# A change to a kernel

A Trainium2 kernel in Tile. Each change is traced through the code before it is run; then its result is given, and at the end why.

## The inputs

From the reference program:

~~~python
D_MODEL = 2048
BATCH = 1
SEQ = 512
DEPTH = 2
N_MIXERS = 2
NORM_EPS = 1e-6
GLA_HEADS = 4
GLA_QK = D_MODEL // 2
GLA_V = D_MODEL
GLA_DK = GLA_QK // GLA_HEADS
GLA_DV = GLA_V // GLA_HEADS
GLA_GATE_RANK = 16
GLA_GATE_TAU = 16.0
GLA_CHUNK = 64
GLA_IN = 2 * GLA_QK + 2 * GLA_V + GLA_GATE_RANK
MLA_HEADS = 16
MLA_Q_RANK = 512
MLA_KV_RANK = 512
MLA_NOPE = 128
MLA_ROPE = 64
MLA_V = 128
MLA_WIDTH = MLA_HEADS * MLA_V
MLA_IN = MLA_Q_RANK + MLA_KV_RANK + MLA_ROPE + MLA_WIDTH
ROPE_THETA = 10000.0
Q_BLOCK = 128
kernel_name = "hybrid_gla_mla_sandwich"
_drawn_inputs = setup_inputs
def setup_inputs(seed: int = 0) -> dict:
    key = jax.random.key(seed)
    ks = jax.random.split(key, 16)
    def w(k, shape):
        return jax.random.normal(k, shape, jnp.float32) * (shape[0] ** -0.5)
    def gain(k, n):
        return 1.0 + 0.05 * jax.random.normal(k, (n,), jnp.float32)
    x = jax.random.normal(ks[0], (BATCH, SEQ, D_MODEL), jnp.float32)
    positions = jnp.broadcast_to(jnp.arange(SEQ, dtype=jnp.int32)[None, :], (BATCH, SEQ))
    return {
        "x": x,
        "positions": positions,
        "l0_pre_norm": gain(ks[1], D_MODEL),
        "l0_gla_w_in": w(ks[2], (D_MODEL, GLA_IN)),
        "l0_gla_w_gk2": w(ks[3], (GLA_GATE_RANK, GLA_QK)),
        "l0_gla_b_gk": 0.1 * jax.random.normal(ks[4], (GLA_QK,), jnp.float32),
        "l0_gla_g_onorm": gain(ks[5], GLA_DV),
        "l0_gla_w_out": w(ks[6], (GLA_V, D_MODEL)),
        "l0_post_norm": gain(ks[7], D_MODEL),
        "l1_pre_norm": gain(ks[8], D_MODEL),
        "l1_mla_w_in": w(ks[9], (D_MODEL, MLA_IN)),
        "l1_mla_g_qa": gain(ks[10], MLA_Q_RANK),
        "l1_mla_w_qb": w(ks[11], (MLA_Q_RANK, MLA_HEADS * (MLA_NOPE + MLA_ROPE))),
        "l1_mla_g_kva": gain(ks[12], MLA_KV_RANK),
        "l1_mla_w_kvb": w(ks[13], (MLA_KV_RANK, MLA_HEADS * (MLA_NOPE + MLA_V))),
        "l1_mla_w_out": w(ks[14], (MLA_WIDTH, D_MODEL)),
        "l1_post_norm": gain(ks[15], D_MODEL),
    }
def setup_inputs(seed=0):
    import zlib
    import numpy as np
    out = dict(_drawn_inputs(seed))
    spreads = {}
    factors = {}
    for name, (base, spread) in spreads.items():
        noise = np.random.default_rng([zlib.crc32(name.encode()), seed]).standard_normal(out[name].shape)
        drawn = base * np.exp(spread * noise) if base else spread * noise
        out[name] = __import__('jax').numpy.asarray(drawn.astype(out[name].dtype))
    for name, factor in factors.items():
        out[name] = (out[name] * factor).astype(out[name].dtype)
    return out
~~~

## The kernel

This version passes the check below. Parts that the changes do not touch are left out, as marked.

~~~python
import math
import numpy as np
import concourse.bass as bass
from concourse import mybir
DT = mybir.dt
F32 = DT.float32
FR = DT.float32r
I32 = DT.int32
U8 = DT.uint8
BF16 = DT.bfloat16
AF = mybir.ActivationFunctionType
ALU = mybir.AluOpType
AX = mybir.AxisListType
P = 128
S = 512
D = 2048
ST = S // P
KT = D // P
EPS = 1e-6
GH = 4
GDK = 256
GDV = 512
GCH = 64
NCH = S // GCH
GRANK = 16
TAU = 16.0
MH = 16
NOPE = 128
ROPE = 64
# ... lines 30 to 32 left out
GQ0, GK0, GV0, GG0, GL0 = 0, 1024, 2048, 4096, 6144
# ... lines 34 to 36 left out
LN_EXP_SET = 6
MAGIC = 1.5 * 2.0 ** 23
def _parts(value, bits):
    out, rest = [], value
    for b in bits:
        e = math.floor(math.log2(abs(rest))) - b + 1
        part = math.floor(rest / 2.0 ** e) * 2.0 ** e
        out.append(part)
        rest -= part
    out.append(float(np.float32(rest)))
    return out
class Trunk:
    def __init__(self, tc, a):
        self.tc, self.nc, self.a = tc, tc.nc, a
    def slot(self, tag, shape, dtype, name):
        return self.sl.tile(shape, dtype, tag=tag, name=name)
    def tmp(self, shape, dtype, name):
        return self.sl.tile(shape, dtype, tag="tmp", name=name, bufs=6)
# ... lines 55 to 60 stand in the diff
        o = 0
        for c0, n in segs:
            nc.sync.dma_start(
# ... lines 64 to 71 stand in the diff
    def mm3(self, out, lh, ll, rh, rl, start, stop):
        t = self.nc.tensor
        t.matmul(out, lh, rh, start=start, stop=False)
        t.matmul(out, ll, rh, start=False, stop=False)
        t.matmul(out, lh, rl, start=False, stop=stop)
    def block_t(self, w, segs, hi, lo, nk, evac):
        nt = sum(n for _, n in segs) // P
        ps = [self.acc(f"acc{t}") for t in range(nt)]
        for k0 in range(0, nk, 2):
            wh, wl = self.chunk(w, k0, 2, segs)
            for t in range(nt):
                c = slice(t * P, (t + 1) * P)
                for kk in range(2):
                    k = k0 + kk
                    self.mm3(ps[t], wh[:, kk, c], wl[:, kk, c], hi[:, k, :], lo[:, k, :],
# ... lines 87 to 120 stand in the diff
    def total(self, parts, name):
        t = self.st.tile([P, 1], F32, tag="ssq", name=name, bufs=4)
        self.nc.vector.tensor_reduce(t, parts, axis=AX.X, op=ALU.add)
        return t
    def build(self):
        tc, a = self.tc, self.a
        from contextlib import ExitStack
        with ExitStack() as ctx:
            pool = lambda name, **k: ctx.enter_context(tc.tile_pool(name=name, **k))
            self.cp = pool("const", bufs=1)
            self.st = pool("stat", bufs=1)
            self.wp = pool("w", bufs=1)
            self.sl = pool("slots", bufs=1)
            self.dr = pool("dr", bufs=1, space=bass.MemoryType.DRAM)
            self.psm = pool("ps_mm", bufs=4, space=bass.MemoryType.PSUM)
            self.pss = pool("ps_sc", bufs=2, space=bass.MemoryType.PSUM)
            self.pst = pool("ps_t", bufs=2, space=bass.MemoryType.PSUM)
# ... lines 138 to 144 stand in the diff
                                lambda k: (self.act_hi[:, k, :], self.act_lo[:, k, :]),
                                self.between)
# ... lines 147 to 196 stand in the diff
        k = self.tmp([P, P], F32, "k")
        v.tensor_copy(ang, posi)
        v.tensor_scalar(ang, ang, invf, None, ALU.mult)
        for mult, bits in ((4096.0, (7, 7, 7, 7)), (1.0, (11, 11))):
            v.tensor_scalar(k, ang, 1.0 / (2.0 * math.pi * mult), MAGIC, ALU.mult, ALU.add)
            v.tensor_scalar(k, k, MAGIC, None, ALU.subtract)
            for part in _parts(2.0 * math.pi * mult, bits):
                v.scalar_tensor_tensor(ang, k, -part, ang, ALU.mult, ALU.add)
        lim = float(np.nextafter(np.float32(math.pi), np.float32(0)))
        sn = self.tmp([P, P], F32, "sn")
        v.tensor_scalar(sn, ang, lim, -lim, ALU.min, ALU.max)
        cs = self.tmp([P, P], F32, "cs")
        v.scalar_tensor_tensor(cs, sn, -1.0, sn, ALU.mult, ALU.max)
        v.tensor_scalar(cs, cs, -1.0, math.pi / 2, ALU.mult, ALU.add)
# ... lines 211 to 218 stand in the diff
        for i, t in enumerate((cs, nsn, sn)):
            nc.gpsimd.dma_start(self.trigd[i].rearrange("b f n -> (b f) n"), t)
    def rows_to_act(self, s, xrow, rstd, gains):
        nc = self.nc
        cols = slice(s * P, (s + 1) * P)
        for g in range(4):
            xn = self.tmp([P, 512], F32, "xn")
            nc.vector.scalar_tensor_tensor(xn, xrow[:, g * 512:(g + 1) * 512], rstd, gains[g],
                                           ALU.mult, ALU.mult)
            pt = self.pst.tile([P, 512], F32, tag="pt", name="xn_t")
            for j in range(4):
                nc.tensor.transpose(pt[:, j * P:(j + 1) * P], xn[:, j * P:(j + 1) * P], self.ident)
# ... lines 231 to 258 stand in the diff
            self.qk_block(h)
            if h:
                ps = [self.acc(f"v_acc{s}") for s in range(ST)]
                self.v_begin()
                self.block_s(w, GV0 + h * GDV, 512, 0, ps, hi, lo, KT, evac=self.v_evac)
            else:
                self.gate_block(h)
            self.scores(h)
            if h + 1 < GH:
                self.decays(h + 1)
            self.values(h)
        for h in range(GH):
            for vt in range(4):
                k = h * 4 + vt
                nc.scalar.copy(hi[:, k, :], self.sg[h][:, vt, :])
                nc.vector.tensor_tensor(lo[:, k, :], self.sg[h][:, vt, :],
                                        hi[:, k, :].bitcast(F32), ALU.subtract)
    def v_begin(self):
        self.vh = [self.slot(f"b{s}", [P, GDV], FR, f"v_hi{s}") for s in range(ST)]
        self.vl = [self.slot(f"b{4 + s}", [P, GDV], FR, f"v_lo{s}") for s in range(ST)]
# ... lines 279 to 316 stand in the diff
            nc.scalar.activation(t, t, AF.Ln, bias=1.0)
            b = self.tmp([P, S], F32, "b")
# ... lines 319 to 363 stand in the diff
        nc = self.nc
        g = self.tmp([P, 512], F32, "gate")
        nc.vector.tensor_scalar(g, ps, -85.0, None, ALU.max)
        nc.scalar.activation(out, g, AF.Exp, scale=-1.0)
        nc.scalar.activation(out, out, AF.Ln, bias=1.0)
        nc.scalar.activation(out, out, AF.Exp, scale=-1.0)
        nc.vector.tensor_tensor(out, out, g, ALU.mult)
    def gate_block(self, h):
        self.sg[h] = self.slot(f"g{h}", [P, 4, S], F32, f"sg{h}")
        self.block_t(self.a["l0_gla_w_in"], [(GG0 + h * GDV, GDV)], self.act_hi, self.act_lo, KT,
# ... lines 374 to 388 stand in the diff
        pa = self.pss.tile([P, 512], F32, tag="sc", name="a_diag")
# ... lines 390 to 419 stand in the diff
        nc, v, te = self.nc, self.nc.vector, self.nc.tensor
        at = lambda t, j: (t[0], t[1], t[2][:, 0:256], t[2][:, 256:384])[j]
        sg = self.sg[h]
        ssq = self.tmp([P, S], F32, "o_ssq")
        for vt in range(4):
            c = slice(vt * P, (vt + 1) * P)
            po = self.pst.tile([P, 512], F32, tag="pt", name="o_t")
            for j in range(ST):
                self.mm3(po[:, j * P:], self.vh[j][:, c], self.vl[j][:, c], at(self.at_h, j),
                         at(self.at_l, j), j == 0, j == ST - 1)
            if vt == 0:
                nc.scalar.activation(ssq, po, AF.Square)
            else:
                sq = self.tmp([P, S], F32, "o_sq")
                nc.scalar.activation(sq, po, AF.Square)
                v.tensor_tensor(ssq, ssq, sq, ALU.add)
            v.tensor_tensor(sg[:, vt, :], po, sg[:, vt, :], ALU.mult)
        pn = self.pst.tile([P, 512], F32, tag="pt", name="o_norm")
        te.matmul(pn, self.ones, ssq, start=True, stop=True)
        r = self.tmp([P, S], F32, "o_rstd")
        nc.scalar.activation(r, pn, AF.Ln, scale=1.0 / GDV, bias=self.eps)
        nc.scalar.activation(r, r, AF.Exp, scale=-0.5)
        for vt in range(4):
            g = self.gcol[:, R_GON + vt:R_GON + vt + 1]
            v.scalar_tensor_tensor(sg[:, vt, :], sg[:, vt, :], g, r, ALU.mult, ALU.mult)
    def out_proj(self, w, gpost, y_of, then):
# ... lines 446 to 451 left out
        hi, lo = Part(0), Part(1)
        gp = [self.gain_slots(f"b{16 + i}") for i in range(4)]
        for i in range(4):
            nc.gpsimd.dma_start(gp[i], gpost[None, i * 512:(i + 1) * 512].to_broadcast([P, 512]))
        self.yo = [None] * ST
        parts = [self.st.tile([P, 5], F32, tag=f"yparts{s}", name=f"yparts{s}") for s in range(ST)]
        def evac(i, c0, n, off):
            def f(s, ps):
                if self.yo[s] is None:
                    self.yo[s] = self.slot(f"g{s}", [P, D], F32, f"yo{s}")
                self.sumsq(ps[:, off:off + n], parts[s][:, i:i + 1])
                b = c0 // 512
                v.tensor_tensor(self.yo[s][:, c0:c0 + n], ps[:, off:off + n],
                                gp[b][:, c0 - b * 512:c0 - b * 512 + n], ALU.mult)
                if i == 4:
                    then(s, self.yo[s], self.rstd_of(self.total(parts[s], "y_ssq"), D, "y_rstd"))
            return f
        for i in range(3):
            ps = [self.acc(f"yo_acc{s}") for s in range(ST)]
            self.block_s(w, i * 512, 512, 0, ps, hi, lo, KT, evac=evac(i, i * 512, 512, 0))
        ps = [self.acc(f"yo_acc{s}") for s in range(ST)]
        self.block_s(w, 1536, 256, 0, ps, hi, lo, KT, evac=evac(3, 1536, 256, 0))
        self.block_s(w, 1792, 256, 256, ps, hi, lo, KT, evac=evac(4, 1792, 256, 256), resident=True)
    def gain_slots(self, tag):
        return self.slot(tag, [P, 512], F32, "gain")
    def between(self, s, yo, rstd):
        nc, v, a = self.nc, self.nc.vector, self.a
        if s == 0:
            self.gpre = [self.slot(f"b{20 + i}", [P, 512], F32, f"gpre{i}") for i in range(4)]
            for i in range(4):
                nc.gpsimd.dma_start(self.gpre[i],
                                    a["l1_pre_norm"][None, i * 512:(i + 1) * 512].to_broadcast([P, 512]))
        r = slice(s * P, (s + 1) * P)
        parts = self.st.tile([P, 4], F32, tag="parts", name="parts", bufs=2)
        for g in range(4):
            c = slice(g * 512, (g + 1) * 512)
            xo = self.slot(f"b{(s * 4 + g) % 8}", [P, 512], F32, "xo")
            nc.gpsimd.dma_start(xo, a["x"][0, r, c])
            v.scalar_tensor_tensor(yo[:, c], yo[:, c], rstd, xo, ALU.mult, ALU.add)
            self.sumsq(yo[:, c], parts[:, g:g + 1])
        nc.sync.dma_start(self.x1d[r, :], yo)
        r1 = self.rstd_of(self.total(parts, "x1_ssq"), D, "x1_rstd")
        self.rows_to_act(s, yo, r1, self.gpre)
    def finish(self, s, yo, rstd):
        nc, v, a = self.nc, self.nc.vector, self.a
        r = slice(s * P, (s + 1) * P)
        for g in range(4):
            c = slice(g * 512, (g + 1) * 512)
            xo = self.tmp([P, 512], F32, "xo")
            nc.gpsimd.dma_start(xo, self.x1d[r, c])
            v.scalar_tensor_tensor(yo[:, c], yo[:, c], rstd, xo, ALU.mult, ALU.add)
            nc.sync.dma_start(a["out"][0, r, c], yo[:, c])
    def mla(self):
        nc, a = self.nc, self.a
        w = a["l1_mla_w_in"]
        hi, lo = self.act_hi, self.act_lo
        cq = self.latent_begin(0, "cq")
        ps = [self.acc(f"cq_acc{s}") for s in range(ST)]
        self.block_s(w, MQ0, 256, 0, ps, hi, lo, KT, resident=True)
# ... lines 511 to 513 left out
        ps = [self.acc(f"ckv_acc{s}") for s in range(ST)]
        self.block_s(w, MKV0, 512, 0, ps, hi, lo, KT, evac=self.latent_evac)
# ... lines 516 to 530 left out
        for h in range(MH):
            if h < 1:
                th, tl = self.slot("b24", [P, S], FR, "y_hi"), self.slot("b25", [P, S], FR, "y_lo")
            elif h < 9:
                th = self.slot(f"b{2 * h - 2}", [P, S], FR, "y_hi")
                tl = self.slot(f"b{2 * h - 1}", [P, S], FR, "y_lo")
            elif h < 10:
                th, tl = self.slot("b22", [P, S], FR, "y_hi"), self.slot("b23", [P, S], FR, "y_lo")
            else:
                th, tl = hi[:, h - 10, :], lo[:, h - 10, :]
# ... lines 541 to 548 left out
    def latent_evac(self, s, ps):
        ssq = self.st.tile([P, 1], F32, tag="ssq", name="lat_ssq", bufs=4)
# ... lines 551 to 555 left out
    def latent_end(self, dst, row):
        nc = self.nc
        for k in range(RK):
            pt = self.pst.tile([P, 512], F32, tag="pt", name="lat_t")
# ... lines 560 to 566 left out
    def key_rope(self):
# ... lines 568 to 576 left out
        ps = self.acc("kr_acc")
        for c in range(2):
            raw = self.wp.tile([P, 8, ROPE], F32, tag="raw", name="kr_raw", bufs=3)
            nc.sync.dma_start(raw, a["l1_mla_w_in"][c * 8 * P:(c + 1) * 8 * P, MR0:MR0 + ROPE]
                              .rearrange("(k p) n -> p k n", p=P))
            wt = self.wp.tile([P, 8, 2 * ROPE], FR, tag="w_hi", name="kr_w", bufs=4)
# ... lines 583 to 608 left out
    def pair_chunk(self, w, c0, hd, cut, k0):
        nc = self.nc
        raw = self.wp.tile([P, 2, 2 * hd], F32, tag="raw", name="pw_raw", bufs=3)
# ... lines 612 to 616 left out
        hi = self.wp.tile([P, 2, 2 * hd], FR, tag="w_hi", name="pw_hi", bufs=4)
        lo = self.wp.tile([P, 2, 2 * hd], FR, tag="w_lo", name="pw_lo", bufs=4)
# ... lines 619 to 621 left out
    def project(self, p):
# ... lines 623 to 635 left out
        ps = [self.acc(f"q_acc{i}") for i in range(3)]
        ch = [self.pair_chunk(a["l1_mla_w_qb"], p * 2 * (NOPE + ROPE), NOPE + ROPE, NOPE, k0)
              for k0 in (0, 2)]
        for i in (2, 0, 1):
            c = slice(i * P, (i + 1) * P)
            for k in range(RK):
                wh, wl = ch[k // 2]
                self.mm3(ps[i], wh[:, k % 2, c], wl[:, k % 2, c], self.cq[0][k], self.cq[1][k],
# ... lines 644 to 646 left out
            else:
                sw = self.tmp([P, S], F32, "qr_sw")
                for g in range(4):
                    nc.scalar.copy(sw[32 * g:32 * g + 32], ps[i][32 * (g ^ 1):32 * (g ^ 1) + 32, :])
                t = self.tmp([P, S], F32, "qr_t")
                v.tensor_tensor(t, ps[i], self.cos, ALU.mult)
                v.tensor_tensor(sw, sw, self.sin, ALU.mult)
                v.tensor_tensor(t, t, sw, ALU.add)
                A, B = slice(0, ROPE), slice(ROPE, P)
                nc.scalar.copy(qr[0][A], t[A])
                v.tensor_tensor(qr[0][B], t[A], qr[0][A].bitcast(F32), ALU.subtract)
                nc.scalar.copy(qr[1][B], t[B])
                v.tensor_tensor(qr[1][A], t[B], qr[1][B].bitcast(F32), ALU.subtract)
        ch = [self.pair_chunk(a["l1_mla_w_kvb"], p * 4 * NOPE, 2 * NOPE, NOPE, k0) for k0 in (0, 2)]
        for i in range(2):
            pk = self.acc(f"k_acc{i}")
            c = slice(i * P, (i + 1) * P)
            for k in range(RK):
                wh, wl = ch[k // 2]
                self.mm3(pk, wh[:, k % 2, c], wl[:, k % 2, c], self.ckv[0][k], self.ckv[1][k],
                         k == 0, k == RK - 1)
            self.split_from(pk, *kn[i])
        for s2 in range(2):
            pv = self.acc(f"v_acc{s2}")
            for i in range(2):
                r = slice((s2 * 2 + i) * P, (s2 * 2 + i + 1) * P)
                for k in range(RK):
                    wh, wl = ch[k // 2]
                    self.mm3(pv[:, i * 256:(i + 1) * 256], self.ckv[0][k][:, r], self.ckv[1][k][:, r],
                             wh[:, k % 2, 256:512], wl[:, k % 2, 256:512], k == 0, k == RK - 1)
            self.split_from(pv, ah[:, b + 4 + s2, :], al[:, b + 4 + s2, :])
    def attend(self, p):
        nc, v, te = self.nc, self.nc.vector, self.nc.tensor
        qn, kn, vv, qr = self.pairs[p]
        for hh in range(2):
            h = 2 * p + hh
            probs = []
            for i in range(ST):
                n = (i + 1) * P
                r = slice(i * P, n)
                sc = self.pss.tile([P, 512], F32, tag="sc", name="sc")
                self.mm3(sc[:, 0:n], qn[hh][0][:, r], qn[hh][1][:, r], kn[hh][0][:, 0:n],
                         kn[hh][1][:, 0:n], True, False)
                te.matmul(sc[:, 0:n], qr[hh][:, r], self.krh[:, 0:n], start=False, stop=False)
                te.matmul(sc[:, 0:n], qr[hh][:, r], self.krl[:, 0:n], start=False, stop=True)
                v.copy_predicated(sc[:, r], self.m_future, self.big)
                m = self.st.tile([P, 1], F32, tag="mx", name="mx", bufs=4)
                v.tensor_reduce(m, sc[:, 0:n], axis=AX.X, op=ALU.max)
                nm = self.st.tile([P, 1], F32, tag="nmx", name="nmx", bufs=4)
                v.tensor_scalar(nm, m, -SCALE, None, ALU.mult)
                pr = self.tmp([P, S], F32, "pr")
                sm = self.st.tile([P, 1], F32, tag="sm", name="sm", bufs=4)
                nc.scalar.activation(pr[:, 0:n], sc[:, 0:n], AF.Exp, scale=SCALE, bias=nm, accum_out=sm)
                rs = self.st.tile([P, 1], F32, tag="rs", name="rs", bufs=4)
                v.reciprocal(rs, sm)
                v.tensor_scalar(pr[:, 0:n], pr[:, 0:n], rs, None, ALU.mult)
                probs.append(pr)
            th = [self.slot(f"b{16 + i}", [P, n], FR, f"pt_h{i}") for i, n in enumerate((512, 384, 384))]
            tl = [self.slot(f"b{19 + i}", [P, n], FR, f"pt_l{i}") for i, n in enumerate((512, 384, 384))]
            for g, js in enumerate(((0,), (1,), (2, 3))):
                pt = self.pst.tile([P, 512], F32, tag="pt", name="pt")
                o = 0
                for j in js:
                    for i in range(j, ST):
                        te.transpose(pt[:, o:o + P], probs[i][:, j * P:(j + 1) * P], self.ident)
                        o += P
                self.split_from(pt[:, 0:o], th[g], tl[g])
            at = lambda t, j: (t[0], t[1], t[2][:, 0:256], t[2][:, 256:384])[j]
            po = self.pst.tile([P, 512], F32, tag="pt", name="o_t")
            for j in range(ST):
                c = slice(hh * P, (hh + 1) * P)
                self.mm3(po[:, j * P:], vv[j][0][:, c], vv[j][1][:, c], at(th, j), at(tl, j),
                         j == 0, j == ST - 1)
            y = self.gates[h // 4][:, h % 4, :]
            v.tensor_tensor(y, po, y, ALU.mult)
_INS = ["x", "positions", "l0_pre_norm", "l0_gla_w_in", "l0_gla_w_gk2", "l0_gla_b_gk",
        "l0_gla_g_onorm", "l0_gla_w_out", "l0_post_norm", "l1_pre_norm", "l1_mla_w_in",
        "l1_mla_g_qa", "l1_mla_w_qb", "l1_mla_g_kva", "l1_mla_w_kvb", "l1_mla_w_out", "l1_post_norm"]
def _constants():
    cf = np.zeros((P, P + 1), np.float32)
    cf[:, 0:P] = np.eye(P, dtype=np.float32)
    inv = 10000.0 ** (-np.arange(0, ROPE, 2, dtype=np.float64) / ROPE)
# ... lines 729 to 737 stand in the diff
    from concourse.bass_utils import run_bass_kernel_spmd
    nc = bacc.Bacc("TRN2", target_bir_lowering=False, num_devices=1)
    given = {n: np.ascontiguousarray(inputs[n]) for n in _INS}
    given.update(_constants())
    arrays, a = {}, {}
    for n, x in given.items():
        arrays[f"in_{n}_dram"] = x
        a[n] = nc.dram_tensor(f"in_{n}_dram", x.shape, DT.from_np(x.dtype), kind="ExternalInput").ap()
    a["out"] = nc.dram_tensor("out_0_dram", (1, S, D), F32, kind="ExternalOutput").ap()
    with tile.TileContext(nc) as tc:
        Trunk(tc, a).build()
    r = run_bass_kernel_spmd(nc, [arrays], core_ids=[0])
    return r.results[0]["out_0_dram"]
~~~

## The check

Each version is built for the chip and then run in the instruction-level simulator with its race detector on. The run must end, and the outputs must be finite and agree with the reference within bounds. A version can fail by a data race, a semaphore race, a deadlock, NaN or inf, wrong values, a read of memory that it has not written, or a refusal by the build. The simulator fills memory that was never written with NaN and refuses most reads of bytes that still belong to an earlier tile. Tile gives a tile its slot at its first write; tiles of one tag take their slots in the order in which the code first writes them, while other ready work may be reordered; a deadlock over slots is found when the kernel is built.

## Change 1, to the kernel above

~~~diff
--- before.py
+++ after.py
@@ -55,6 +55,8 @@
     def acc(self, name):
         return self.psm.tile([P, 512], F32, tag="mm", name=name)
     def chunk(self, w, k0, nk, segs):
+        return self.chunk_split(self.chunk_load(w, k0, nk, segs))
+    def chunk_load(self, w, k0, nk, segs):
         nc = self.nc
         wd = sum(n for _, n in segs)
         raw = self.wp.tile([P, nk, wd], F32, tag="raw", name="w_raw", bufs=3)
@@ -64,8 +66,11 @@
                 raw[:, :, o:o + n],
                 w[k0 * P:(k0 + nk) * P, c0:c0 + n].rearrange("(k p) n -> p k n", p=P))
             o += n
-        hi = self.wp.tile([P, nk, wd], FR, tag="w_hi", name="w_hi", bufs=4)
-        lo = self.wp.tile([P, nk, wd], FR, tag="w_lo", name="w_lo", bufs=4)
+        return raw
+    def chunk_split(self, raw):
+        nc = self.nc
+        hi = self.wp.tile(list(raw.shape), FR, tag="w_hi", name="w_hi", bufs=4)
+        lo = self.wp.tile(list(raw.shape), FR, tag="w_lo", name="w_lo", bufs=4)
         nc.scalar.copy(hi, raw)
         nc.vector.tensor_tensor(lo, raw, hi.bitcast(F32), ALU.subtract)
         return hi, lo
@@ -87,34 +92,37 @@
                              k == 0, k == nk - 1)
                 if k0 + 2 == nk:
                     evac(t, ps[t])
+    def part_s(self, s, k0, w, ps, cols, hi, lo, nk):
+        r = slice(s * P, (s + 1) * P)
+        for kk in range(w[0].shape[1]):
+            k = k0 + kk
+            self.mm3(ps[s][:, cols], hi[:, k, r], lo[:, k, r], w[0][:, kk, :], w[1][:, kk, :],
+                     k == 0, k == nk - 1)
     def block_s(self, w, c0, width, off, ps, hi, lo, nk, evac=None, resident=False):
         step = 1024 // width
         cols = slice(off, off + width)
-        def part(s, k0, wh, wl):
-            r = slice(s * P, (s + 1) * P)
-            for kk in range(step):
-                k = k0 + kk
-                self.mm3(ps[s][:, cols], hi[:, k, r], lo[:, k, r], wh[:, kk, :], wl[:, kk, :],
-                         k == 0, k == nk - 1)
-            if evac is not None and k0 + step == nk:
-                evac(s, ps[s])
+        ks = range(0, nk, step)
         if resident:
-            ws = [self.chunk(w, k0, step, [(c0, width)]) for k0 in range(0, nk, step)]
+            ws = [self.chunk(w, k0, step, [(c0, width)]) for k0 in ks]
             for s in range(ST):
-                for i, (wh, wl) in enumerate(ws):
-                    part(s, i * step, wh, wl)
+                for k0, wt in zip(ks, ws):
+                    self.part_s(s, k0, wt, ps, cols, hi, lo, nk)
+                if evac is not None:
+                    evac(s, ps[s])
         else:
-            for k0 in range(0, nk, step):
-                wh, wl = self.chunk(w, k0, step, [(c0, width)])
+            for k0 in ks:
+                wt = self.chunk(w, k0, step, [(c0, width)])
                 for s in range(ST):
-                    part(s, k0, wh, wl)
+                    self.part_s(s, k0, wt, ps, cols, hi, lo, nk)
+                    if evac is not None and k0 + step == nk:
+                        evac(s, ps[s])
     def split_from(self, ps, hi, lo):
         self.nc.scalar.copy(hi, ps)
         self.nc.vector.tensor_tensor(lo, ps, hi.bitcast(F32), ALU.subtract)
     def rstd_of(self, ssq, n, name, width=1):
         r = self.st.tile([P, width], F32, tag="rstd", name=name, bufs=6)
         self.nc.scalar.activation(r, ssq, AF.Ln, scale=1.0 / n, bias=self.eps)
-        self.nc.scalar.activation(r, r, AF.Exp, scale=-0.5)
+        self.last_norm = self.nc.scalar.activation(r, r, AF.Exp, scale=-0.5)
         return r
     def sumsq(self, src, acc_col):
         self.nc.scalar.activation(self.junk[:, :src.shape[-1]], src, AF.Square, accum_out=acc_col)
@@ -138,7 +146,7 @@
             self.act_hi = self.sl.tile([P, KT, S], FR, tag="act_hi", name="act_hi")
             self.act_lo = self.sl.tile([P, KT, S], FR, tag="act_lo", name="act_lo")
             self.x1d = self.dr.tile([S, D], F32, name="x1d")
-            self.constants()
+            self.ln_exp_set()
             self.start()
             self.gla()
             ssq = self.out_proj(a["l0_gla_w_out"], a["l0_post_norm"],
@@ -147,50 +155,82 @@
             self.mla()
             self.out_proj(a["l1_mla_w_out"], a["l1_post_norm"],
                           lambda k: (self.yh[k], self.yl[k]), self.finish)
+    def ln_exp_set(self):
+        nc = self.nc
+        return nc.scalar.add_instruction(mybir.InstLoadActFuncSet(
+            name=nc.get_next_instruction_name(), act_func_set_id=LN_EXP_SET, ins=[], outs=[]))
+    def start(self):
+        nc, a, cp = self.nc, self.a, self.cp
+        xs = a["x"][0]
+        xt = [self.slot(f"g{s}", [P, D], F32, f"x{s}") for s in range(ST)]
+        rows4 = self.tmp([ST, 512], F32, "gain_rows")
+        sel = self.tmp([ST, 4 * P], F32, "row_select")
+        cf = cp.tile([P, P + 1], F32, name="cf")
+        for g in range(4):
+            c = slice(g * 512, (g + 1) * 512)
+            nc.sync.dma_start(xt[0][:, c], xs[0:P, c])
+            if g == 0:
+                nc.scalar.dma_start(rows4, a["l0_pre_norm"].rearrange("(r c) -> r c", c=512))
+                nc.scalar.dma_start(sel, a["select"])
+                nc.scalar.dma_start(cf, a["consts"])
+        self.ident, self.invf = cf[:, 0:P], cf[:, P:P + 1]
+        self.eps = cp.tile([P, 1], F32, name="eps")
+        nc.vector.memset(self.eps, EPS)
+        self.junk = cp.tile([P, 512], BF16, name="junk")
+        gpre = [self.slot(f"b{16 + i}", [P, 512], F32, f"gpre{i}") for i in range(4)]
+        for g in range(4):
+            pt = self.pss.tile([P, 512], F32, tag="sc", name="gain_b")
+            nc.tensor.matmul(pt, sel[:, g * P:(g + 1) * P], rows4, start=True, stop=True)
+            nc.scalar.copy(gpre[g], pt)
+        w = a["l0_gla_w_in"]
+        load = lambda i: self.chunk_load(w, 4 * i, 4, [(GV0, 256)])
+        raws = [load(0)]
+        nc.sync.dma_start(xt[1], xs[P:2 * P, :])
+        raws += [load(1), load(2)]
+        nc.sync.dma_start(xt[2], xs[2 * P:3 * P, :])
+        ws = []
+        self.v_ps = [self.acc(f"v_acc{s}") for s in range(ST)]
+        for s in range(ST):
+            parts = self.st.tile([P, 4], F32, tag="parts", name="parts", bufs=2)
+            for g in range(4):
+                self.sumsq(xt[s][:, g * 512:(g + 1) * 512], parts[:, g:g + 1])
+            rstd = self.rstd_of(self.total(parts, "x_ssq"), D, "x_rstd")
+            self.rows_to_act(s, xt[s], rstd, gpre)
+            for i in range(4):
+                if s == 0:
+                    if i == 3:
+                        raws.append(load(3))
+                        nc.sync.dma_start(xt[3], xs[3 * P:4 * P, :])
+                    ws.append(self.chunk_split(raws[i]))
+                self.part_s(s, 4 * i, ws[i], self.v_ps, slice(0, 256), self.act_hi, self.act_lo, KT)
     def constants(self):
         nc, a, cp = self.nc, self.a, self.cp
-        xs = a["x"][0]
-        self.xt = []
-        for s in range(ST):
-            t = self.slot(f"g{s}", [P, D], F32, f"x{s}")
-            nc.sync.dma_start(t, xs[s * P:(s + 1) * P, :])
-            self.xt.append(t)
         q = nc.gpsimd
-        q2 = nc.scalar
         posi = self.tmp([P, P], I32, "posi")
         for b in range(ST):
-            q2.dma_start(posi[b * 32:(b + 1) * 32, :],
-                         a["positions"][0:1, b * P:(b + 1) * P].to_broadcast([32, P]))
-        cf = cp.tile([P, P + 1], F32, name="cf")
-        q2.dma_start(cf, a["consts"])
-        self.ident, invf = cf[:, 0:P], cf[:, P:P + 1]
-        gpre = [self.slot(f"b{21 + i}", [P, 512], F32, f"gpre{i}") for i in range(4)]
-        for i in range(4):
-            q.dma_start(gpre[i], a["l0_pre_norm"][None, i * 512:(i + 1) * 512].to_broadcast([P, 512]))
-        self.gpre = gpre
+            q.dma_start(posi[b * 32:(b + 1) * 32, :],
+                        a["positions"][0:1, b * P:(b + 1) * P].to_broadcast([32, P]))
         cm = cp.tile([P, 2 * P], U8, name="cm")
         mi = self.tmp([P, 2 * P], I32, "masks")
         q.dma_start(mi, a["masks"])
         nc.vector.tensor_copy(cm, mi)
-        self.m_chunk, self.m_future = cm[:, 0:P], cm[:, P:2 * P]
+        self.m_past, self.m_future = cm[:, 0:P], cm[:, P:2 * P]
         rows = self.tmp([P, P], F32, "rows")
         for r0, name in ((R_BGK, "l0_gla_b_gk"), (R_GON, "l0_gla_g_onorm"),
                          (R_GQA, "l1_mla_g_qa"), (R_GKV, "l1_mla_g_kva")):
             n = a[name].shape[0] // P
             q.dma_start(rows[r0:r0 + n, :], a[name].rearrange("(r c) -> r c", c=P))
-        self.eps = cp.tile([P, 1], F32, name="eps")
-        nc.vector.memset(self.eps, EPS)
         self.ones = cp.tile([P, P], F32, name="ones")
         nc.gpsimd.memset(self.ones, 1.0)
         big = cp.tile([P, 1], F32, name="big")
         nc.gpsimd.memset(big, -3.0e38)
         self.big = big.to_broadcast([P, P])
-        self.junk = cp.tile([P, 512], BF16, name="junk")
-        self.trig(posi, invf)
         pt = self.pst.tile([P, 512], F32, tag="pt", name="gcols")
         nc.tensor.transpose(pt[:, 0:NROWS], rows[0:NROWS, :], self.ident[0:NROWS, 0:NROWS])
         self.gcol = cp.tile([P, NROWS], F32, name="gcol")
         nc.vector.tensor_copy(self.gcol, pt[:, 0:NROWS])
+        with self.tc.issue_after(self.last_norm.ins):
+            self.trig(posi, self.invf)
     def trig(self, posi, invf):
         nc, v = self.nc, self.nc.vector
         ang = self.tmp([P, P], F32, "ang")
@@ -211,8 +251,7 @@
         nc.scalar.activation(cs, cs, AF.Sin)
         last = nc.scalar.activation(sn, sn, AF.Sin)
         with self.tc.issue_after(last.ins):
-            self.ln_exp = nc.scalar.add_instruction(mybir.InstLoadActFuncSet(
-                name=nc.get_next_instruction_name(), act_func_set_id=LN_EXP_SET, ins=[], outs=[]))
+            self.ln_exp = self.ln_exp_set()
         nsn = self.tmp([P, P], F32, "nsn")
         v.tensor_scalar(nsn, sn, -1.0, None, ALU.mult)
         self.trigd = self.dr.tile([3, ST, 32, P], F32, name="trigd")
@@ -231,28 +270,17 @@
             self.split_from(pt.rearrange("p (k n) -> p k n", n=P),
                             self.act_hi[:, 4 * g:4 * g + 4, cols],
                             self.act_lo[:, 4 * g:4 * g + 4, cols])
-    def start(self):
-        nc = self.nc
-        for s in range(ST):
-            parts = self.st.tile([P, 4], F32, tag="parts", name="parts", bufs=2)
-            for g in range(4):
-                self.sumsq(self.xt[s][:, g * 512:(g + 1) * 512], parts[:, g:g + 1])
-            ssq = self.total(parts, "x_ssq")
-            with self.tc.issue_after(self.ln_exp.ins):
-                rstd = self.rstd_of(ssq, D, "x_rstd")
-            self.rows_to_act(s, self.xt[s], rstd, self.gpre)
     def gla(self):
         nc, a = self.nc, self.a
         w = a["l0_gla_w_in"]
         hi, lo = self.act_hi, self.act_lo
         self.vh, self.vl, self.sg = None, None, [None] * GH
-        self.restart = None
-        ps = [self.acc(f"v_acc{s}") for s in range(ST)]
-        self.block_s(w, GV0, 256, 0, ps, hi, lo, KT, resident=True)
+        self.constants()
         self.v_begin()
-        self.block_s(w, GV0 + 256, 256, 256, ps, hi, lo, KT, evac=self.v_evac)
+        self.block_s(w, GV0 + 256, 256, 256, self.v_ps, hi, lo, KT, evac=self.v_evac)
         self.gk_low()
-        self.decays(0)
+        with self.tc.issue_after(self.ln_exp.ins):
+            self.decays(0)
         for h in range(GH):
             if h:
                 self.gate_block(h)
@@ -279,38 +307,52 @@
     def v_evac(self, s, ps):
         self.split_from(ps, self.vh[s], self.vl[s])
     def gk_low(self):
-        nc, a = self.nc, self.a
+        nc, v, a = self.nc, self.nc.vector, self.a
         raw = self.tmp([P, KT, GRANK], F32, "gkl_raw")
         nc.gpsimd.dma_start(raw, a["l0_gla_w_in"][:, GL0:GL0 + GRANK].rearrange("(k p) n -> p k n", p=P))
-        wl = self.tmp([P, KT, 2 * GRANK], FR, "gkl_w")
+        wl = self.slot("g1", [P, KT, 3 * GRANK], FR, "gkl_w")
+        nc.gpsimd.memset(wl[:, :, GRANK:2 * GRANK].bitcast(F32), 0.0)
         nc.scalar.copy(wl[:, :, 0:GRANK], raw)
-        nc.vector.tensor_tensor(wl[:, :, GRANK:], raw, wl[:, :, 0:GRANK].bitcast(F32), ALU.subtract)
+        v.tensor_tensor(wl[:, :, 2 * GRANK:], raw, wl[:, :, 0:GRANK].bitcast(F32), ALU.subtract)
+        m = 3 * GRANK
         ps = self.acc("gkl_acc")
         for k in range(KT):
-            nc.tensor.matmul(ps[0:2 * GRANK, :], wl[:, k, :], self.act_hi[:, k, :], start=k == 0, stop=False)
-            nc.tensor.matmul(ps[0:2 * GRANK, :], wl[:, k, :], self.act_lo[:, k, :], start=False, stop=k == KT - 1)
-        t = self.slot("g3", [2 * GRANK, 1024 + 512], F32, "gk2")
-        for i in range(2):
-            nc.gpsimd.dma_start(t[i * GRANK:(i + 1) * GRANK, 0:1024], a["l0_gla_w_gk2"])
-        nc.vector.tensor_copy(t[:, 1024:], ps[0:2 * GRANK, :])
-        self.wgk2, self.gkl = t[:, 0:1024], t[:, 1024:]
+            nc.tensor.matmul(ps[0:m, :], wl[:, k, :], self.act_hi[:, k, :], start=k == 0, stop=False)
+            nc.tensor.matmul(ps[0:m, :], wl[:, k, :], self.act_lo[:, k, :], start=False, stop=k == KT - 1)
+        A, B, C = slice(0, GRANK), slice(32, 32 + GRANK), slice(64, 64 + GRANK)
+        w2 = self.slot("b24", [96, 512], F32, "w2a"), self.slot("b20", [96, 512], F32, "w2b")
+        both = self.slot("g3", [96, 1024 + S], FR, "gk2_r")
+        self.w2, self.g2 = both[:, 0:1024], both[:, 1024:]
+        for i, t in enumerate(w2):
+            c = slice(i * 512, (i + 1) * 512)
+            nc.gpsimd.memset(t, 0.0)
+            for r in (A, B, C):
+                nc.gpsimd.dma_start(t[r, :], a["l0_gla_w_gk2"][:, c])
+            nc.scalar.copy(self.w2[:, c], t)
+            v.tensor_tensor(self.w2[B, c], t[B, :], self.w2[B, c].bitcast(F32), ALU.subtract)
+        g = self.tmp([GRANK, S], F32, "gkl")
+        nc.scalar.copy(g, ps[B, :])
+        v.tensor_tensor(g, ps[A, :], g, ALU.add)
+        nc.gpsimd.memset(self.g2.bitcast(F32), 0.0)
+        nc.scalar.copy(self.g2[A, :], g)
+        nc.scalar.copy(self.g2[B, :], g)
+        v.tensor_tensor(self.g2[C, :], g, self.g2[A, :].bitcast(F32), ALU.subtract)
         self.restart = self.slot("b25", [P, S], F32, "restart")
         nc.gpsimd.memset(self.restart, 1.0)
-        nc.gpsimd.memset(self.restart.rearrange("p (c t) -> p c t", t=GCH)[:, :, 0:1], 0.0)
+        nc.gpsimd.memset(self.restart.rearrange("p (j t) -> p j t", t=P)[:, :, 0:1], 0.0)
     def decays(self, h):
         nc, v = self.nc, self.nc.vector
-        ch = lambda t: t.rearrange("p (c t) -> p c t", t=GCH)
-        self.eb = [self.slot(f"b{14 + d}", [P, S], F32, f"eb{d}") for d in range(2)]
-        self.enb = [self.slot(f"b{16 + d}", [P, S], F32, f"enb{d}") for d in range(2)]
-        self.etl = [self.slot(f"b{18 + d}", [P, S], F32, f"etl{d}") for d in range(2)]
-        self.ecl = self.slot("b20", [P, 2, ST, GCH], F32, "ecl")
-        tot = self.st.tile([P, 2, NCH], F32, tag="tot", name="tot", bufs=1)
-        bs = []
+        tl = lambda t: t.rearrange("p (j t) -> p j t", t=P)
+        names = ("eqm", "ekm", "eqs", "eke")
+        self.e = [[self.slot(f"b{14 + 2 * i + d}", [P, S], F32, f"{n}{d}") for d in range(2)]
+                  for i, n in enumerate(names)]
+        eqm, ekm, eqs, eke = self.e
+        tot = self.st.tile([P, 2, 3], F32, tag="tot", name="tot", bufs=1)
         for d in range(2):
             j = h * 2 + d
             bias = self.gcol[:, R_BGK + j:R_BGK + j + 1]
             z = self.pss.tile([P, 512], F32, tag="sc", name="z")
-            nc.tensor.matmul(z, self.wgk2[:, j * P:(j + 1) * P], self.gkl, start=True, stop=True)
+            nc.tensor.matmul(z, self.w2[:, j * P:(j + 1) * P], self.g2, start=True, stop=True)
             t = self.tmp([P, S], F32, "soft")
             nc.scalar.activation(t, z, AF.Abs, bias=bias)
             nc.scalar.activation(t, t, AF.Exp, scale=-1.0)
@@ -319,45 +361,29 @@
             v.tensor_scalar(b, z, bias, 0.0, ALU.add, ALU.min)
             v.tensor_tensor(t, b, t, ALU.subtract)
             v.tensor_tensor_scan(b, self.restart, t, 0.0, ALU.mult, ALU.add)
-            nc.scalar.activation(self.eb[d], b, AF.Exp, scale=1.0 / TAU)
-            nc.scalar.activation(self.enb[d], b, AF.Exp, scale=-1.0 / TAU)
-            v.tensor_copy(tot[:, d, :, None], ch(b)[:, :, GCH - 1:GCH])
-            bs.append(b)
-        tl = self.st.tile([P, 2, NCH], F32, tag="tl", name="tl", bufs=1)
-        v.tensor_copy(tl, tot)
-        v.tensor_tensor(tl[:, :, 0::2], tot[:, :, 0::2], tot[:, :, 1::2], ALU.add)
-        for d in range(2):
-            t = self.tmp([P, NCH, GCH], F32, "tl_b")
-            v.tensor_tensor(t, tl[:, d, :, None].to_broadcast([P, NCH, GCH]), ch(bs[d]), ALU.subtract)
-            nc.scalar.activation(self.etl[d], t.rearrange("p c t -> p (c t)"), AF.Exp, scale=1.0 / TAU)
-            u = self.tmp([P, ST, GCH], F32, "cl_b")
-            v.tensor_tensor(u, tot[:, d, 0::2, None].to_broadcast([P, ST, GCH]), ch(bs[d])[:, 0::2, :],
-                            ALU.subtract)
-            nc.scalar.activation(self.ecl[:, d], u, AF.Exp, scale=1.0 / TAU)
-        pre = self.st.tile([P, 2, NCH], F32, tag="pre", name="pre", bufs=1)
-        for d in range(2):
-            v.tensor_tensor_scan(pre[:, d, :], self.ones[:, 0:NCH], tot[:, d, :], 0.0, ALU.mult, ALU.add)
-        fd = self.st.tile([P, 2, 12], F32, tag="fd", name="fd", bufs=1)
-        o = 0
-        for jt in range(3):
-            n = 6 - 2 * jt
-            v.tensor_tensor(fd[:, :, o:o + n], pre[:, :, 2 * jt + 1:7],
-                            pre[:, :, 2 * jt + 1:2 * jt + 2].to_broadcast([P, 2, n]), ALU.subtract)
-            o += n
-        self.fd = self.st.tile([P, 2, 12], F32, tag="fde", name="fde", bufs=1)
-        nc.scalar.activation(self.fd, fd, AF.Exp, scale=1.0 / TAU)
+            nc.scalar.activation(eqs[d], b, AF.Exp, scale=1.0 / TAU)
+            v.tensor_tensor(tl(t), tl(b), tl(b)[:, :, GCH - 1:GCH].to_broadcast([P, ST, P]), ALU.subtract)
+            nc.scalar.activation(eqm[d], t, AF.Exp, scale=1.0 / TAU)
+            nc.scalar.activation(ekm[d], t, AF.Exp, scale=-1.0 / TAU)
+            u = self.tmp([P, S], F32, "to_end")
+            v.tensor_tensor(tl(u), tl(b)[:, :, P - 1:P].to_broadcast([P, ST, P]), tl(b), ALU.subtract)
+            nc.scalar.activation(eke[d], u, AF.Exp, scale=1.0 / TAU)
+            ends = tl(b)[:, 1:3, P - 1]
+            v.tensor_copy(tot[:, d, 0::2], ends)
+            v.tensor_tensor(tot[:, d, 1:2], tot[:, d, 0:1], tot[:, d, 2:3], ALU.add)
+        self.between_tiles = self.st.tile([P, 2, 3], F32, tag="btw", name="btw", bufs=1)
+        nc.scalar.activation(self.between_tiles, tot, AF.Exp, scale=1.0 / TAU)
     def qk_block(self, h):
-        nc, v = self.nc, self.nc.vector
-        eb, enb, etl, ecl = self.eb, self.enb, self.etl, self.ecl
-        ch = lambda t: t.rearrange("p (c t) -> p c t", t=GCH)
+        v = self.nc.vector
+        eqm, ekm, eqs, eke = self.e
         def evac(t, ps):
             d = t % 2
             if t < 2:
-                v.scalar_tensor_tensor(eb[d], ps, GDK ** -0.5, eb[d], ALU.mult, ALU.mult)
+                v.scalar_tensor_tensor(eqm[d], ps, GDK ** -0.5, eqm[d], ALU.mult, ALU.mult)
+                v.scalar_tensor_tensor(eqs[d], ps, GDK ** -0.5, eqs[d], ALU.mult, ALU.mult)
             else:
-                v.tensor_tensor(enb[d], ps, enb[d], ALU.mult)
-                v.tensor_tensor(etl[d], ps, etl[d], ALU.mult)
-                v.tensor_tensor(ecl[:, d], ch(ps)[:, 0::2, :], ecl[:, d], ALU.mult)
+                v.tensor_tensor(ekm[d], ps, ekm[d], ALU.mult)
+                v.tensor_tensor(eke[d], ps, eke[d], ALU.mult)
         self.block_t(self.a["l0_gla_w_in"], [(GQ0 + h * GDK, GDK), (GK0 + h * GDK, GDK)],
                      self.act_hi, self.act_lo, KT, evac)
     def silu(self, out, ps):
@@ -374,15 +400,12 @@
                      lambda t, ps: self.silu(self.sg[h][:, t, :], ps))
     def scores(self, h):
         nc, v, te = self.nc, self.nc.vector, self.nc.tensor
-        qe, ke, kt, kc = self.eb, self.enb, self.etl, self.ecl
-        qj0 = [self.slot(f"b{21 + d}", [P, 384], F32, f"qj0{d}") for d in range(2)]
-        qj1 = [self.slot(f"b{23 + d}", [P, 384], F32, f"qj1{d}") for d in range(2)]
+        qm, km, qs, ke = self.e
+        qf = [self.slot(f"b{22 + d}", [P, 384], F32, f"qf{d}") for d in range(2)]
         for d in range(2):
-            for dst, c0, f0, n in ((qj0[d][:, 0:384], 2, 0, 6), (qj1[d][:, 0:256], 4, 6, 4),
-                                   (qj1[d][:, 256:384], 6, 10, 2)):
-                v.tensor_tensor(dst.rearrange("p (c t) -> p c t", t=GCH),
-                                qe[d][:, c0 * GCH:].rearrange("p (c t) -> p c t", t=GCH),
-                                self.fd[:, d, f0:f0 + n, None].to_broadcast([P, n, GCH]), ALU.mult)
+            for i, c in enumerate((2, 3, 3)):
+                v.tensor_scalar(qf[d][:, i * P:(i + 1) * P], qs[d][:, c * P:(c + 1) * P],
+                                self.between_tiles[:, d, i:i + 1], None, ALU.mult)
         self.at_h = [self.slot(f"b{8 + i}", [P, n], FR, f"at_h{i}") for i, n in enumerate((512, 384, 384))]
         self.at_l = [self.slot(f"b{11 + i}", [P, n], FR, f"at_l{i}") for i, n in enumerate((512, 384, 384))]
         at = lambda t, j: (t[0], t[1], t[2][:, 0:256], t[2][:, 256:384])[j]
@@ -390,30 +413,25 @@
         for j in range(ST):
             c = slice(j * P, (j + 1) * P)
             for d in range(2):
-                te.matmul(pa[:, c], ke[d][:, c], qe[d][:, c], start=d == 0, stop=d == 1)
-        pb = self.pss.tile([P, 512], F32, tag="sc", name="a_half")
-        for j in range(ST):
-            for d in range(2):
-                te.matmul(pb[0:GCH, j * GCH:(j + 1) * GCH], kc[:, d, j, :],
-                          qe[d][:, (2 * j + 1) * GCH:(2 * j + 2) * GCH], start=d == 0, stop=d == 1)
+                te.matmul(pa[:, c], km[d][:, c], qm[d][:, c], start=d == 0, stop=d == 1)
         dg = self.tmp([P, ST, P], F32, "a_dg")
         nc.gpsimd.memset(dg, 0.0)
-        v.copy_predicated(dg, self.m_chunk[:, None, :].to_broadcast([P, ST, P]),
+        v.copy_predicated(dg, self.m_past[:, None, :].to_broadcast([P, ST, P]),
                           pa.rearrange("p (j c) -> p j c", c=P))
-        nc.scalar.copy(dg[0:GCH, :, GCH:P], pb[0:GCH, 0:ST * GCH].rearrange("p (j c) -> p j c", c=GCH))
         for j in range(ST):
             hi, lo = at(self.at_h, j)[:, 0:P], at(self.at_l, j)[:, 0:P]
             nc.scalar.copy(hi, dg[:, j, :])
             v.tensor_tensor(lo, dg[:, j, :], hi.bitcast(F32), ALU.subtract)
         p0 = self.pss.tile([P, 512], F32, tag="sc", name="a_off0")
-        for d in range(2):
-            te.matmul(p0[:, 0:384], kt[d][:, 0:P], qj0[d], start=d == 0, stop=d == 1)
+        p1 = self.pss.tile([P, 512], F32, tag="sc", name="a_off1")
+        for ps, j, q, o, n in ((p0, 0, lambda d: qs[d][:, P:2 * P], 0, P),
+                               (p0, 0, lambda d: qf[d][:, 0:2 * P], P, 2 * P),
+                               (p1, 1, lambda d: qs[d][:, 2 * P:3 * P], 0, P),
+                               (p1, 1, lambda d: qf[d][:, 2 * P:3 * P], P, P),
+                               (p1, 2, lambda d: qs[d][:, 3 * P:4 * P], 2 * P, P)):
+            for d in range(2):
+                te.matmul(ps[:, o:o + n], ke[d][:, j * P:(j + 1) * P], q(d), start=d == 0, stop=d == 1)
         self.split_from(p0[:, 0:384], self.at_h[0][:, P:512], self.at_l[0][:, P:512])
-        p1 = self.pss.tile([P, 512], F32, tag="sc", name="a_off1")
-        for d in range(2):
-            te.matmul(p1[:, 0:256], kt[d][:, P:2 * P], qj1[d][:, 0:256], start=d == 0, stop=d == 1)
-        for d in range(2):
-            te.matmul(p1[:, 256:384], kt[d][:, 2 * P:3 * P], qj1[d][:, 256:384], start=d == 0, stop=d == 1)
         self.split_from(p1[:, 0:256], self.at_h[1][:, P:384], self.at_l[1][:, P:384])
         self.split_from(p1[:, 256:384], self.at_h[2][:, P:256], self.at_l[2][:, P:256])
     def values(self, h):
@@ -729,9 +747,10 @@
     cf[:, P] = np.tile(inv.astype(np.float32), 4)
     i, j = np.arange(P)[:, None], np.arange(P)[None, :]
     masks = np.zeros((P, 2 * P), np.int32)
-    masks[:, 0:P] = (i // GCH == j // GCH) & (i <= j)
+    masks[:, 0:P] = i <= j
     masks[:, P:] = j > i
-    return {"consts": cf, "masks": masks}
+    return {"consts": cf, "masks": masks,
+            "select": np.repeat(np.eye(ST, dtype=np.float32), P, axis=1)}
 def kernel(**inputs):
     import concourse.bacc as bacc
     import concourse.tile as tile
~~~

### Trace

1. Hunks in order.
 - `chunk` becomes `chunk_load` (tag `raw`, 3 buffers) plus `chunk_split` (tags `w_hi`, `w_lo`, 4 each).
 - `block_s` uses a method `part_s`. `rstd_of` records `last_norm`.
 - `build` calls `ln_exp_set()` first. `constants()` moves into `gla`.
 - `start` loads x (g0..g3) and gains (b16..b19 through a select matmul in `sc` banks), and computes the first half of v in the four `mm` banks.
 - `trig` runs under `issue_after(last_norm)`.
 - `gk_low` uses 48 output rows and a 96-row split operand (g1, g3, b24, b20).
 - `decays` produces eqm, ekm, eqs, eke in b14..b21, plus `tot` and `btw`.
 - `qk_block` and `scores` follow, with `qf` in b22/b23. Mask 0 becomes `i <= j`, and input `select` is added.

2. `chunk_split` and `part_s`. Width 256 gives step 4 and raw [128,4,256]. `w[0].shape[1]` is 4, so k = k0..k0+3. Width 512 gives step 2. In the resident path the evac follows the last chunk of each s, as before. In the other path the test is `k0 + step == nk`, that is 12+4 or 14+2 = 16. The arithmetic is unchanged.

3. Gain broadcast. `np.repeat(eye(4), 128, axis=1)` has shape [4,512], and columns g*128..g*128+127 are one in row g only. `matmul(pt, sel[:, g*P:(g+1)*P], rows4)` gives out[p,n] = rows4[g,n], which is gain g*512+n. Both operands are F32 with K=4 and N=512, exactly one bank. `rows4` and `sel` are written by whole-tile DMAs first. `ident` and `eps` are also assigned before `rows_to_act` and `rstd_of`.

4. Can the loads in `start` deadlock? The sync order is x0 (four pieces), raw0, x1, raw1, raw2, x2, then raw3, x3. raw3 reuses raw0's slot, and `chunk_split(raws[0])` stands at i=0, before `load(3)` at i=3. That split needs raw0 and engine work that depends only on x0 and the gains, all loaded earlier. The four `w_hi`/`w_lo` pairs stay live until s=3. Their fifth users come in the second half's `block_s`, after s=3's matmuls. No cycle.

5. PSUM in `start`: `mm` 4 + `sc` 2 + `pt` 2 = 8 banks. `v_ps` holds all four `mm` banks until `v_evac`. `constants` takes only a `pt` bank, and `gkl_acc` comes after the evacs. Does the second half's start clear matter? The Trainium skill's PSUM page says the first matmul clears bits over the bank, not data. Columns 0:256 have finished accumulating by k=15 for each s, so their data stay.

6. `constants` and `trig`. The `tmp` first writes are posi, masks, rows, ang, k, sn, cs, and later ones. The seventh, cs, and nsn after it take whichever slot is free: posi is freed by `v.tensor_copy(ang, posi)`, masks by the copy to `cm`, rows by the transpose. No cycle within six buffers. The outer edge source is the last `rstd_of` Exp of `start`, already traced. The nested block adds the load behind the last Sin, so edges only point backward.

7. Activation tables. The x norms use Ln and Exp with the first load ahead of them. Sin waits for the last norm. The reload follows the last Sin, and `decays(0)` follows the reload. Could silu's Exp of `gate_block(0)` slip before the reload? Its accumulators reuse `mm` banks freed by qk evacs, which read eqm from `decays(0)`. Closed. `v_evac` and `gk_low` only copy on ScalarE, and the skill's ScalarE page puts copy in every set.

8. `gk_low` weights. Columns 0:16 are the rounded hi, 16:32 memset zero, 32:48 the remainder; every column is written. The output `ps[0:48]` has hi product in A (0:16) and remainder product in B (32:48). `g = ps[B]`, then `ps[A] + g`: one PSUM and one SBUF input, starting at partitions 0 and 0. Operand starts are 0, 32 and 64 throughout.

9. The 96-row operand. `t` is zeroed and gets three copies of w. `w2[A]`=hi, `w2[B]`=w−hi, `w2[C]`=hi. `g2[A]`=g_hi, `g2[B]`=g_hi, `g2[C]`=g−g_hi. The contraction is hi·g_hi + lo·g_hi + hi·g_lo, the same three terms as `mm3`. Rows 16:32, 48:64 and 80:96 are zero in both. The memsets through `.bitcast(F32)` put F32 zeros under FR tiles; zero has the same bits in either. Whether a builder check demands an FR writer there is not shown, so it remains a residual risk.

10. Slot life in `gk_low`. gkl_w takes g1, 16·48·4 = 3072 B of 8192 B, after x1 and before sg1. `both` takes g3 at 1536·4 = 6144 B. Its last read is `decays(3)`, called at h=2, before `gate_block(3)` writes sg3. w2b in b20 is last read in `gk_low`, before eke0 of `decays(0)`. b24 is free until the mla.

11. `decays`. `restart` is zero at positions 0, 128, 256, 384, so the scan restarts per tile. `t = b − b[63]` per tile. eqm·ekm yields exp((b_q−b_k)/16). The exponent spans at most 64 steps of about 0.8/16 each, roughly 3 to 4, so no overflow is expected from these inputs. `t` is overwritten only after the scan reads it. eke = exp((b[127]−b)/16) and eqs = exp(b/16).

12. `tot` indices. `tl(b)[:, 1:3, P-1]` is [128,2], written to columns 0 and 2 as T1 and T2; column 1 gets T1+T2. All six values per partition are written before the Exp.

13. `scores`. The diagonal `matmul(km, qm)` has keys on partitions, and mask `i <= j` keeps causal pairs over the whole 128-tile. This covers the removed half-block `pb`. `dg` is memset before the predicated copy.
 - qf: i=0 is tile 2·T1, i=1 is tile 3·(T1+T2), i=2 is tile 3·T2.
 - p0: columns 0:128 are key 0/query 1 (no factor), 128:384 are key 0/queries 2,3.
 - p1: key 1/query 2, key 1/query 3 with T2 (`qf[:,256:384]`), key 2/query 3.
 
 Each pair carries exp(T of the tiles strictly between). The splits cover columns 0:384 of both banks, and their at_h destinations keep the old layout. p0 and p1 are two `sc` tiles; a third, pa, is released by the copy into `dg`, which waits on no later tile.

14. Reuse across h. eqm..eke, btw and tot are rewritten by `decays(h+1)`, traced after `scores(h)`. `values(h)` reads only at_h/at_l, vh/vl, sg and ones. `qk_block` scales eqm and eqs by GDK^-0.5 once each, and ekm and eke by k once each. Nothing printed still reads `fd`, `ecl`, `self.xt` or `m_chunk`. `ones` is still written.

15. Other operand checks. `between_tiles[:, d, i:i+1]` is [128,1]. Mixed-type matmuls do not occur: w2 with g2 is FR/FR, km with qm is F32/F32. Slot b22/b23 holds 384·4 = 1536 B.

16. Weighing. No certain fault was found. The riskiest new access is the `z` matmul over 96 rows with gaps, closed by `nc.gpsimd.memset(t, 0.0)` and `nc.gpsimd.memset(self.g2.bitcast(F32), 0.0)`. A build refusal over those F32-written FR bytes is the leading residual, followed by the nested `issue_after`. The forecast is a pass.

Verdict before the run: it passes the check (chance of passing: 83 in 100).

### Result

The version passed the check.

## Why change 1 passed

A near version deadlocked:

~~~text
DeadlockException: Deadlock detected!
Tile sg1_1626 (needed by I-1855, InstActivation from kernel.py::393) is waiting for a slot of tag 'g1' of pool 'slots' (bufs=1); all of that tag's slots are held by gkl_r_863.
Tile o_t_2549 (needed by I-2550, InstMatmult from kernel.py::79) is waiting for a slot of tag 'pt' of pool 'ps_t' (bufs=2); all of that tag's slots are held by o_t_2517, o_t_2532.
Tile acc0_2861 (needed by I-2872, InstMatmult from kernel.py::79) is waiting for a slot of tag 'mm' of pool 'ps_mm' (bufs=4); all of that tag's slots are held by acc0_2593, acc1_2594, acc2_2595, acc3_2596.
[cut]
~~~

From that version to this one:

~~~diff
--- before.py
+++ after.py
@@ -311,5 +311,5 @@
         raw = self.tmp([P, KT, GRANK], F32, "gkl_raw")
         nc.gpsimd.dma_start(raw, a["l0_gla_w_in"][:, GL0:GL0 + GRANK].rearrange("(k p) n -> p k n", p=P))
-        wl = self.slot("g3", [P, KT, 3 * GRANK], FR, "gkl_w")
+        wl = self.slot("g1", [P, KT, 3 * GRANK], FR, "gkl_w")
         nc.gpsimd.memset(wl[:, :, GRANK:2 * GRANK].bitcast(F32), 0.0)
         nc.scalar.copy(wl[:, :, 0:GRANK], raw)
@@ -322,5 +322,6 @@
         A, B, C = slice(0, GRANK), slice(32, 32 + GRANK), slice(64, 64 + GRANK)
         w2 = self.slot("b24", [96, 512], F32, "w2a"), self.slot("b20", [96, 512], F32, "w2b")
-        self.w2 = self.slot("g2", [96, 1024], FR, "w2_r")
+        both = self.slot("g3", [96, 1024 + S], FR, "gk2_r")
+        self.w2, self.g2 = both[:, 0:1024], both[:, 1024:]
         for i, t in enumerate(w2):
             c = slice(i * 512, (i + 1) * 512)
@@ -333,5 +334,4 @@
         nc.scalar.copy(g, ps[B, :])
         v.tensor_tensor(g, ps[A, :], g, ALU.add)
-        self.g2 = self.slot("g1", [96, S], FR, "gkl_r")
         nc.gpsimd.memset(self.g2.bitcast(F32), 0.0)
         nc.scalar.copy(self.g2[A, :], g)
~~~

The easiest break is the life of the gate operands across heads. `decays(h + 1)` reads `self.w2` and `self.g2` in every iteration up to h=2, where it runs as `decays(3)`. `gate_block(h)` takes slot `g{h}`, and from h=1 on it runs before that iteration's `decays`. Only g3 is untouched until the last read has been issued, because `sg3` is first written at h=3. The line `both = self.slot("g3", [96, 1024 + S], FR, "gk2_r")` puts both operands there.

The near version used `self.g2 = self.slot("g1", [96, S], FR, "gkl_r")`. Its message names this directly: sg1 waits for tag 'g1', held by gkl_r_863. At h=1 the gate needs g1, while `decays(2)` and `decays(3)`, traced later, still read `gkl_r`. The `pt` and `mm` waits in the message are likely consequences. The near version's `self.slot("g2", [96, 1024], FR, "w2_r")` has the same order against sg2 at h=2, though the printed message does not reach it. The `gkl_w` tile now in g1 is harmless, since its last matmul is in `gk_low`. The deciding rule is in the task's statement of Tile's slots and in the message: first writes within a tag follow code order, and a held slot blocks the next tile.

The trace in hindsight. The forecast was right. Step 10 decided it: last read in `decays(3)` at h=2, before sg3; recounted, 3072 B and 6144 B in an 8192 B slot hold. Step 14 is false in "reads only at_h/at_l, vh/vl, sg and ones": `values` also reads `self.gcol` and `self.eps`, both kept whole, so its conclusion stands. Step 16 named the zero rows as the riskiest access, while the near run shows that the slot choice of step 10 was. The pass settles, for the checker, the doubts over F32 memsets under FR tiles and over the nested `issue_after`. The range in step 11 was an estimate. Chip behaviour is not run.

To carry over. When a scratch operand is placed in a single-buffer slot that a per-head tile will take later, find its last read over all heads and check that this read comes before the code that first writes the next tile of that tag.
